# A change to a kernel

A Trainium2 kernel in Tile. Each change is traced through the code before it is run; then its result is given, and at the end why.

## The inputs

From the reference program:

~~~python
D_MODEL = 1024
BATCH = 1
SEQ = 256
DEPTH = 2
PLE_DIM = 256
BLOCK = 128
EPS = 1e-6
ROPE_THETA = 10000.0
MLA_HEADS = 8
MLA_Q_LORA = 384
MLA_KV_LORA = 256
MLA_NOPE = 64
MLA_ROPE = 32
MLA_V = 64
MLA_IN = MLA_Q_LORA + MLA_KV_LORA + MLA_ROPE
MLA_OUT = MLA_HEADS * MLA_V
DIFF_HEADS = 4
DIFF_QK = 64
DIFF_V = 2 * DIFF_QK
DIFF_QK_W = DIFF_HEADS * 2 * DIFF_QK
DIFF_IN = 2 * DIFF_QK_W + DIFF_HEADS * DIFF_V
DIFF_OUT = DIFF_HEADS * DIFF_V
SB_HEADS = 8
SB_DIM = 64
SB_W = SB_HEADS * SB_DIM
SB_IN = 3 * SB_W
SB_OUT = SB_W
D_IN = MLA_IN + DIFF_IN + SB_IN
N_BRANCH = 3
D_FF = 2816
kernel_name = "hybrid_mla_diff_stickbreak_macaron_ple"
~~~

The reference program's inputs, by name, type and shape:

~~~text
x: float32 [1, 256, 1024]
p: float32 [2, 1, 256, 256]
g_ffn1: float32 [2, 1024]
w1_a: float32 [2, 1024, 2816]
w3_a: float32 [2, 1024, 2816]
w2_a: float32 [2, 2816, 1024]
g_mix: float32 [2, 1024]
w_in: float32 [2, 1024, 3744]
g_cq: float32 [2, 384]
g_ckv: float32 [2, 256]
w_uq: float32 [2, 384, 768]
w_ukv: float32 [2, 256, 1024]
lambda_q1: float32 [2, 64]
lambda_k1: float32 [2, 64]
lambda_q2: float32 [2, 64]
lambda_k2: float32 [2, 64]
g_subln: float32 [2, 128]
w_o_mla: float32 [2, 512, 1024]
w_o_diff: float32 [2, 512, 1024]
w_o_sb: float32 [2, 512, 1024]
w_branch_gate: float32 [2, 1024, 3072]
w_out: float32 [2, 1024, 1024]
g_ffn2: float32 [2, 1024]
w1_b: float32 [2, 1024, 2816]
w3_b: float32 [2, 1024, 2816]
w2_b: float32 [2, 2816, 1024]
g_ple: float32 [2, 1024]
w_ple_gate: float32 [2, 1024, 1024]
w_ple_proj: float32 [2, 256, 1024]
g_final: float32 [1024]
~~~

## The kernel

This version passes the check below. Parts that the changes do not touch are left out, as marked.

~~~python
import math
from contextlib import ExitStack
import concourse.bass as bass
import concourse.tile as tile
from concourse import mybir
from concourse._compat import with_exitstack
F32 = mybir.dt.float32
F32R = mybir.dt.float32r
AF = mybir.ActivationFunctionType
ALU = mybir.AluOpType
PSUM = bass.MemoryType.PSUM
P = 128
L = 2
S = 256
TB = S // P
D = 1024
KT = D // P
FF = 2816
FC = 256
NFC = FF // FC
EPS = 1e-6
NEG = -1.0e30
MLA_H, DIFF_H, SB_H = 8, 4, 8
ROPE_T = 10000.0
SLOPE = [2.0 ** (-8.0 * (j + 1) / DIFF_H) for j in range(DIFF_H)]
U = 1024
@with_exitstack
def trunk(ctx: ExitStack, tc: tile.TileContext, a: dict, out: bass.AP):
    nc = tc.nc
    V, A, G, PE = nc.vector, nc.scalar, nc.gpsimd, nc.tensor
    cp = ctx.enter_context(tc.tile_pool(name="cp", bufs=1))
    wp = ctx.enter_context(tc.tile_pool(name="wp", bufs=1))
    sp = ctx.enter_context(tc.tile_pool(name="sp", bufs=6))
    ps = ctx.enter_context(tc.tile_pool(name="ps", bufs=2, space=PSUM))
    n_tile = [0]
    def nm(s):
        n_tile[0] += 1
        return f"{s}_{n_tile[0]}"
    def const(name, shape):
        t = cp.tile(shape, F32, tag=name, name=name)
        tc.keep_in_program_order(nc.sync.dma_start(t, a[name]))
        return t
    cp.tile([P, 96], F32, tag="pad", name="pad")
    xhi = cp.tile([P, TB, KT, P], F32R, tag="xhi", name="xhi")
    xlo = cp.tile([P, TB, KT, P], F32R, tag="xlo", name="xlo")
    h = [cp.tile([P, D], F32, tag=f"h{tb}", name=f"h{tb}") for tb in range(TB)]
    cp.tile([P, 32], F32, tag="pad2", name="pad2")
    A.preload_act_table_set("silu_and_others")
    gcol = cp.tile([P, L, 4, KT], F32, tag="gcol", name="gcol")
# ... lines 50 to 54 left out
    ones = cp.tile([P, P], F32, tag="ones", name="ones")
    G.memset(ones, 1.0)
    nones = cp.tile([P, P], F32R, tag="nones", name="nones")
    A.mul(nones, ones, -1.0)
    mhalf = cp.tile([P, 1], F32, tag="mhalf", name="mhalf")
    G.memset(mhalf, -0.5)
    def load(src, n=U, pool=None, step=U):
        raw = wp.tile([P, U], F32, tag="raw", name=nm("raw"), bufs=4)
        if pool is None:
            hi = wp.tile([P, U], F32R, tag="whi", name=nm("whi"), bufs=7)
            lo = wp.tile([P, U], F32R, tag="wlo", name=nm("wlo"), bufs=7)
        else:
            hi = pool.tile([P, U], F32R, tag="whi", name=nm("whi"), bufs=4)
            lo = pool.tile([P, U], F32R, tag="wlo", name=nm("wlo"), bufs=4)
        for i in range(0, n, step):
            c = slice(i, min(i + step, n))
            nc.sync.dma_start(raw[:, c], src[:, c])
            A.copy(hi[:, c], raw[:, c])
            V.tensor_tensor(out=lo[:, c], in0=raw[:, c], in1=hi[:, c].bitcast(F32), op=ALU.subtract)
        return hi, lo
    def split_w(w):
        hi = wp.tile([P, U], F32R, tag="whi", name=nm("whi"), bufs=7)
        lo = wp.tile([P, U], F32R, tag="wlo", name=nm("wlo"), bufs=7)
        split_T(w, hi, lo)
        return hi, lo
    def behind(ins, table):
        order = mybir.DependencyInfo(mybir.DependencyClass.NoSync, mybir.DependencyReason.DATA)
        tc.add_manual_dep(ins.ins, table.ins.name, order, reason="behind")
    def mm3(o, lhs, rhs, first, last, **more):
        PE.matmul(o, lhs[0], rhs[0], start=first, stop=False, **more)
        PE.matmul(o, lhs[0], rhs[1], start=False, stop=False, **more)
        PE.matmul(o, lhs[1], rhs[0], start=False, stop=last, **more)
    def bank(tag, bufs):
        return ps.tile([P, 512], F32, tag=tag, name=nm(tag), bufs=bufs)
    def bank_mm():
        return bank("mm", 2)
    def bank_tr():
        return bank("tr", 2)
    def bank_acc():
        return bank("acc", 4)
    def x_at(tb, kt):
        return xhi[:, tb, kt, :], xlo[:, tb, kt, :]
    def small(name, w=1):
        return sp.tile([P, w], F32, tag=f"sm{w}", name=nm(name), bufs=12)
    def scratch():
        return sp.tile([P, 512], F32, tag="xg", name=nm("xg"), bufs=2)
    def rsqrt_mean(ss, d):
        m = small("ms")
        G.tensor_scalar(out=m, in0=ss, scalar1=1.0 / d, scalar2=EPS, op0=ALU.mult, op1=ALU.add)
        r = sp.tile([P, 1], F32, tag="rr", name=nm("r"), bufs=24)
        G.tensor_tensor(out=r, in0=m, in1=mhalf, op=ALU.pow)
        return r
    def split_T(t, hi, lo):
        A.copy(hi, t)
        V.tensor_tensor(out=lo, in0=t, in1=hi.bitcast(F32), op=ALU.subtract)
    def split_g(src, hi, lo, g):
        A.activation(hi, src, AF.Copy, scale=g)
        V.scalar_tensor_tensor(
            out=lo, in0=src, scalar=g, in1=hi.bitcast(F32), op0=ALU.mult, op1=ALU.subtract,
        )
    def norm_T(tb, g):
        for n in range(2):
            t = bank_tr()
            for j in range(4):
                k = 4 * n + j
                PE.transpose(t[:, j * P : (j + 1) * P], h[tb][:, k * P : (k + 1) * P], ident)
            xg = scratch()
            x4 = xg.rearrange("p (j t) -> p j t", j=4)
            gb = g[:, 4 * n : 4 * n + 4, None].to_broadcast([P, 4, P])
            V.tensor_tensor(out=x4, in0=t.rearrange("p (j t) -> p j t", j=4), in1=gb, op=ALU.mult)
            split_T(x4, xhi[:, tb, 4 * n : 4 * n + 4, :], xlo[:, tb, 4 * n : 4 * n + 4, :])
    def norm_r(tb, cuts=(0, 512, D)):
        n = len(cuts) - 1
        ss = small("ss", n)
        for i in range(n):
            junk = sp.tile([P, 512], F32, tag="junk", name=nm("junk"), bufs=1)
            w = cuts[i + 1] - cuts[i]
            A.activation(junk[:, :w], h[tb][:, cuts[i] : cuts[i + 1]], AF.Square, accum_out=ss[:, i : i + 1])
        part = ss[:, 0:1]
        for i in range(1, n - 1):
            t = small("ss1")
            G.tensor_tensor(out=t, in0=part, in1=ss[:, i : i + 1], op=ALU.add)
            part = t
        t = small("ss1")
        G.tensor_scalar(out=t, in0=part, scalar1=1.0 / D, scalar2=EPS, op0=ALU.mult, op1=ALU.add)
        m = small("ms")
        G.tensor_scalar(out=m, in0=ss[:, n - 1 : n], scalar1=1.0 / D, scalar2=t, op0=ALU.mult, op1=ALU.add)
        rr = sp.tile([P, 1], F32, tag="rr", name=nm("r"), bufs=24)
        G.tensor_tensor(out=rr, in0=m, in1=mhalf, op=ALU.pow)
        return rr
    pend = []
    def settle():
        while pend:
            pend.pop()()
    def ffn(li, w13, w2, r, g, first=False, aside=None):
        nonlocal ident
        with tc.tile_pool(name=nm("fp"), bufs=3) as fp:
            def wtile():
                return fp.tile([P, U], F32, tag="wr", name=nm("wr"), bufs=12)
            def t512(name):
                return fp.tile([P, 512], F32, tag="t512", name=nm(name), bufs=5)
            if first:
                un0 = start(wtile)
            acc = []
            ffT = {}
            opened = {}
            prs = {}
            def up(c, un, bank, then=None):
                os = []
                for tb in range(TB):
                    o = bank()
                    for kt in range(KT):
                        w = [x[:, (kt % 2) * 512 : (kt % 2) * 512 + 512] for x in un[kt // 2]]
                        mm3(o, x_at(tb, kt), w, kt == 0, kt == KT - 1)
                        if kt == 1:
                            settle()
                    os.append(o)
                    if r is not None:
                        gated(c, tb, o, r[tb])
                    if tb == 0 and then is not None:
                        then()
                return os
            def up_unit(c, i, os):
                un = load(w13[li, c, i])
                if i == 0:
                    os.extend(bank_mm() for _ in range(TB))
                for tb in range(TB):
                    for kt in (2 * i, 2 * i + 1):
                        w = [x[:, (kt % 2) * 512 : (kt % 2) * 512 + 512] for x in un]
                        mm3(os[tb], x_at(tb, kt), w, kt == 0, kt == KT - 1)
                if i == 3:
                    for tb in range(TB):
                        gated(c, tb, os[tb], r[tb])
            def gated(c, tb, o, scale):
                act = fp.tile([P, FC], F32, tag="act", name=nm("act"), bufs=2)
                A.activation(act, o[:, :FC], AF.Silu, scale=scale)
                pr = fp.tile([P, FC], F32, tag="pr", name=nm("pr"), bufs=6)
                V.scalar_tensor_tensor(
                    out=pr, in0=o[:, FC:], scalar=scale, in1=act, op0=ALU.mult, op1=ALU.mult
                )
                prs[c, tb] = pr
            def turn(c):
                fhi = fp.tile([P, 2, S], F32R, tag="fhi", name=nm("fhi"), bufs=4)
                flo = fp.tile([P, 2, S], F32R, tag="flo", name=nm("flo"), bufs=4)
                ffT[c] = (fhi, flo)
                t = bank_tr()
                for tb in range(TB):
                    for j in range(2):
                        PE.transpose(
                            t[:, j * S + tb * P : j * S + (tb + 1) * P], prs[c, tb][:, j * P : (j + 1) * P], ident
                        )
                split_T(t.rearrange("p (j t) -> p j t", j=2), fhi, flo)
            def down(c, j, w, tb, n):
                kt = 2 * c + j
                f = [x[:, j, tb * P : (tb + 1) * P] for x in ffT[c]]
                mm3(acc[2 * tb + n], f, [x[:, n * 512 : (n + 1) * 512] for x in w], kt == 0, kt == 2 * NFC - 1)
            def down_unit(c, j):
                w = load(w2[li, 2 * c + j])
                for tb in range(TB):
                    for n in range(2):
                        down(c, j, w, tb, n)
            fx = {1: [x[:, 0, 0:4, :] for x in (xhi, xlo)], 2: [x[:, 0, 4:8, :] for x in (xhi, xlo)]}
            def x_forms():
                rho = small("rho")
                V.reciprocal(rho, r[0])
                V.tensor_tensor(out=rho, in0=rho, in1=r[1], op=ALU.mult)
                dg = scratch()[:, :P]
                V.tensor_scalar_mul(dg, ident, rho)
                o = bank_tr()
                PE.matmul(o[:, :P], ones, dg, start=True, stop=True)
                rb = fp.tile([P, P], F32, tag="rb", name=nm("rb"), bufs=1)
                A.copy(rb, o[:, :P])
                ts = [wtile() for _ in range(3)]
                a10, a11, a00, a01, s1 = [ts[i // 2][:, (i % 2) * 512 : (i % 2) * 512 + 512] for i in range(5)]
                yield
                def v4(t):
                    return t.rearrange("p (j t) -> p j t", j=4)
                def sub(out, a, b):
                    V.tensor_tensor(out=out, in0=a, in1=b, op=ALU.subtract)
                def quarter(t):
                    q = [fp.tile([P, 4, P], F32R, tag=f"q{i}", name=nm("q"), bufs=5) for i in range(2)]
                    split_T(v4(t), *q)
                    return q
                def whole(t, tb, n):
                    c = slice(4 * n, 4 * n + 4)
                    V.tensor_tensor(
                        out=v4(t), in0=xhi[:, tb, c, :].bitcast(F32), in1=xlo[:, tb, c, :].bitcast(F32), op=ALU.add
                    )
                    if tb:
                        V.tensor_tensor(out=v4(t), in0=v4(t), in1=rb[:, None, :].to_broadcast([P, 4, P]), op=ALU.mult)
                whole(a10, 1, 0)
                whole(a11, 1, 1)
                sub(s1, a10, a11)
                fx[5] = quarter(s1)
                yield
                whole(a00, 0, 0)
                whole(a01, 0, 1)
                sub(s1, s1, a00)
                V.tensor_tensor(out=a01, in0=a01, in1=s1, op=ALU.add)
                fx[3] = quarter(a01)
                yield
                fx[6] = quarter(s1)
                sub(a10, a00, a10)
                fx[7] = quarter(a10)
                fx[4] = quarter(a11)
                yield
            ORDER = (1, 2, 5, 3, 6, 7, 4)
            def pair(c, bank):
                t = {q: [wtile() for _ in range(2)] for q in "xywz"}
                fw = {}
                quarters = {"x": (0, 0), "y": (1, 0), "w": (0, 1), "z": (1, 1)}
                def at(q, u):
                    kh, nh = quarters[q]
                    return w13[li, c + nh, 2 * kh + u]
                def fetch(q):
                    for u in range(2):
                        nc.sync.dma_start(t[q][u], at(q, u))
                def add(q, other):
                    for u in range(2):
                        V.tensor_tensor(out=t[q][u], in0=t[q][u], in1=t[other][u], op=ALU.add)
                def plus(q, other):
                    for u in range(2):
                        nc.gpsimd.dma_start(t[q][u], at(other, u), accum_op=ALU.add)
                def form(i):
                    if i == 1:
                        add("x", "w")
                    elif i == 2:
                        add("x", "z")
                    elif i == 3:
                        plus("w", "z")
                    else:
                        add("y", "x")
                def make(i):
                    fw[i] = [split_w(w) for w in t[{1: "x", 2: "y", 5: "x", 3: "z", 6: "x", 7: "w", 4: "y"}[i]]]
                def product(o, i, start=False):
                    for kt in range(4):
                        m = [y[:, (kt % 2) * 512 : (kt % 2) * 512 + 512] for y in fw[i][kt // 2]]
                        mm3(o, [y[:, kt, :] for y in fx[i]], m, start and kt == 0, kt == 3, skip_group_check=True)
                def sum_(out, a, b, op=ALU.add):
                    V.tensor_tensor(out=out, in0=a, in1=b, op=op)
                def products():
                    o = bank()
                    product(o, 1, True)
                    m1 = t512("m1")
                    A.copy(m1, o)
                    yield
                    product(o, 2)
                    gated(c, 0, o, r[0])
                    yield
                    o = bank()
                    product(o, 5, True)
                    c5 = t512("c5")
                    A.copy(c5, o)
                    yield
                    product(o, 3)
                    v = t512("v")
                    A.copy(v, o)
                    yield
                    o = bank()
                    product(o, 6, True)
                    u2 = t512("u2")
                    sum_(u2, o, m1)
                    sum_(v, v, u2, ALU.subtract)
                    gated(c + 1, 0, v, r[0])
                    yield
                    product(o, 7)
                    sum_(m1, o, m1)
                    sum_(c5, c5, m1, ALU.subtract)
                    gated(c + 1, 1, c5, r[0])
                    yield
                    o = bank()
                    product(o, 4, True)
                    sum_(m1, o, m1)
                    gated(c, 1, m1, r[0])
                    yield
                return make, fetch, form, products()
            def block(now, plan, then=None):
                make, _, form, ps = now
                following = None
                k = 0
                for kind, *arg in plan:
                    if kind == "S":
                        if k < 6:
                            make(ORDER[k + 1])
                        if k < 4:
                            form((1, 2, 3, 4)[k])
                        if then is not None:
                            if k == 2:
                                following = pair(*then)
                                following[1]("x")
                            elif k == 3:
                                following[1]("y")
                            elif k == 4:
                                following[1]("w")
                            elif k == 5:
                                following[1]("z")
                            elif k == 6:
                                following[0](1)
                        next(ps)
                        k += 1
                    elif kind == "P":
                        up_unit(*arg, opened.setdefault(arg[0], []))
                    elif kind == "D":
                        down_unit(*arg)
                    elif kind == "F":
                        next(forms, None)
                    else:
                        turn(*arg)
                return following
            forms = x_forms()
            os0 = up(0, un0 if first else [load(w13[li, 0, i]) for i in range(4)], bank_mm)
            wg = pair(5, bank_tr)
            un = []
            for i in range(4):
                un.append(load(w13[li, 1, i]))
                if first and i < 2:
                    load_h(i)
                if not first and i > 0:
                    wg[1]("xyw"[i - 1])
            if first:
                ident = const("ident", [P, P])
                r = [norm_r(tb) for tb in range(TB)]
                for tb, o in enumerate(os0):
                    gated(0, tb, o, r[tb])
                for q in "xyw":
                    wg[1](q)
                up(1, un, bank_acc, lambda: next(forms))
            else:
                for _ in forms:
                    pass
                up(1, un, bank_mm)
            wg[1]("z")
            acc.extend(bank_acc() for _ in range(4))
            turn(0)
            wg[0](1)
            if first:
                later()
            wg = block(wg, [
                ("P", 2, 0), ("F",), ("S",), ("D", 0, 0), ("F",), ("S",), ("P", 2, 1), ("F",), ("S",),
                ("D", 0, 1), ("P", 2, 2), ("S",), ("T", 1), ("P", 2, 3), ("S",), ("P", 3, 0), ("S",),
                ("P", 3, 1), ("D", 1, 0), ("S",), ("T", 2),
            ], (7, bank_tr))
            wg = block(wg, [
                ("S",), ("P", 3, 2), ("T", 6), ("D", 1, 1), ("T", 5), ("S",), ("P", 3, 3), ("D", 2, 0), ("S",),
                ("P", 4, 0), ("D", 2, 1), ("S",), ("T", 3), ("P", 4, 1), ("D", 6, 0), ("S",), ("D", 6, 1),
                ("S",), ("D", 5, 0), ("S",),
            ], (9, bank_tr))
            if aside is not None:
                aside()
            block(wg, [
                ("S",), ("D", 5, 1), ("T", 8), ("P", 4, 2), ("T", 7), ("S",), ("D", 3, 0), ("P", 4, 3), ("S",),
                ("D", 3, 1), ("S",), ("D", 8, 0), ("S",), ("D", 8, 1), ("T", 4), ("S",), ("D", 7, 0), ("S",),
                ("D", 7, 1), ("T", 10),
            ])
            block((None, None, None, iter(())), [
                ("D", 4, 0), ("T", 9), ("D", 4, 1),
            ])
            un = {(c, j): load(w2[li, 2 * c + j]) for c in (9, 10) for j in range(2)}
            ro = []
            for tb in range(TB):
                for n in range(2):
                    for c, j in un:
                        down(c, j, un[c, j], tb, n)
                    hn = h[tb][:, n * 512 : (n + 1) * 512]
                    V.scalar_tensor_tensor(
                        out=hn, in0=acc[2 * tb + n], scalar=0.5, in1=hn, op0=ALU.mult, op1=ALU.add
                    )
                    if tb == 1 and n == 0:
                        norm_T(0, g)
                ro.append(norm_r(tb))
            pend.append(lambda: norm_T(1, g))
            return ro
    def mixer(li, r, g_next):
        with tc.tile_pool(name=nm("xp"), bufs=1) as xp, tc.tile_pool(name=nm("tp"), bufs=2) as tp:
            HALF = (slice(0, P), slice(P, 3 * P))
            TOK = (slice(0, P), slice(P, 2 * P))
            made = {}
            def make_rbc():
                rbc = xp.tile([P, S], F32, tag="rbc", name=nm("rbc"))
                o = bank_tr()
                for tb in range(TB):
                    dg = scratch()[:, :P]
                    V.tensor_scalar_mul(dg, ident, r[tb])
                    PE.matmul(o[:, TOK[tb]], ones, dg, start=True, stop=True)
                A.copy(rbc, o[:, :S])
                made["rbc"] = rbc
            def make_lam():
                dots = small("dots", 2)
                j64 = sp.tile([P, 64], F32, tag="j64", name=nm("j64"), bufs=2)
                for i in range(2):
                    V.tensor_tensor(out=j64, in0=lamv[:, li, 2 * i, :], in1=lamv[:, li, 2 * i + 1, :], op=ALU.mult)
                    V.reduce_sum(dots[:, i : i + 1], j64, axis=mybir.AxisListType.X)
                ex = small("ex", 2)
                A.activation(ex, dots, AF.Exp)
                lam = sp.tile([P, 1], F32, tag="lam", name=nm("lam"), bufs=2)
                lam_init = 0.8 - 0.6 * math.exp(-0.3 * li)
                V.scalar_tensor_tensor(
                    out=lam, in0=ex[:, 0:1], scalar=lam_init, in1=ex[:, 1:2], op0=ALU.add, op1=ALU.subtract
                )
                gs = sp.tile([P, 1], F32, tag="gs", name=nm("gs"), bufs=2)
                V.tensor_scalar_mul(gs, gsub[:, li : li + 1], 1.0 - lam_init)
                made["lam"], made["gs"] = lam, gs
            def qk_proj(base, name):
                t = made[name] = xp.tile([P, 8, S], F32, tag="w0" if base else "w2", name=nm(name))
                for i in range(8):
                    w = load(a["wqk"][li, base + i])
                    o = bank_mm()
                    for kt in range(KT):
                        wl = [x[:, kt * P : (kt + 1) * P] for x in w]
                        xr = [xhi[:, :, kt, :], xlo[:, :, kt, :]]
                        mm3(o[:, :S].rearrange("p (b t) -> p b t", b=TB), wl, xr, kt == 0, kt == KT - 1)
                    sc = 1.0 if i >= 4 else 0.125 if base else 0.125 / SLOPE[i]
                    V.scalar_tensor_tensor(
                        out=t[:, i, :], in0=o[:, :S], scalar=sc, in1=made["rbc"], op0=ALU.mult, op1=ALU.mult
                    )
                    yield 1
            def v_proj(i, name):
                v = made[name] = xp.tile([P, TB, 512], F32, tag="vA" if i else "vB", name=nm(name))
                un = [load(a["wv"][li, i, j]) for j in range(4)]
                for tb in range(TB):
                    o = bank_mm()
                    for kt in range(KT):
                        w = [x[:, (kt % 2) * 512 : (kt % 2) * 512 + 512] for x in un[kt // 2]]
                        mm3(o, x_at(tb, kt), w, kt == 0, kt == KT - 1)
                        if kt == 1:
                            settle()
                    A.mul(v[:, tb, :], o, r[tb])
                    yield 2
            def gates(b):
                if b == 2:
                    gl = xp.tile([P, 2, TB, 512], F32, tag="w1", name=nm("gate"))
                for n in range(2):
                    if b == 2:
                        gt = gl[:, n]
                    else:
                        gt = xp.tile([P, TB, 512], F32, tag="gate", name=nm("gate"), bufs=4)
                    made["gate", b, n] = gt
                    un = [load(a["wg"][li, b, n, j]) for j in range(4)]
                    for tb in range(TB):
                        o = bank_mm()
                        for kt in range(KT):
                            w = [x[:, (kt % 2) * 512 : (kt % 2) * 512 + 512] for x in un[kt // 2]]
                            mm3(o, x_at(tb, kt), w, kt == 0, kt == KT - 1)
                        A.mul(gt[:, tb, :], o, r[tb])
                        yield 2
            def squash(b):
                for n in range(2):
                    gt = made["gate", b, n]
                    behind(A.activation(gt, gt, AF.Sigmoid), made["table"])
            def proj_o(b, name):
                y = made[name]
                squash(b)
                if b == 0:
                    made["merged"] = xp.tile([P, TB, D], F32, tag="w0", name=nm("merged"))
                merged = made["merged"]
                for n in range(2):
                    c = slice(n * 512, (n + 1) * 512)
                    gt = made["gate", b, n]
                    un = [load(a["wo"][li, b, n, j]) for j in range(2)]
                    for tb in range(TB):
                        o = bank_mm()
                        for kt in range(4):
                            w = [x[:, (kt % 2) * 512 : (kt % 2) * 512 + 512] for x in un[kt // 2]]
                            mm3(o, [x[:, kt, TOK[tb]] for x in y], w, kt == 0, kt == 3)
                        mc = merged[:, tb, c]
                        if b == 0:
                            V.tensor_tensor(out=mc, in0=o, in1=gt[:, tb, :], op=ALU.mult)
                        else:
                            t = scratch()
                            V.tensor_tensor(out=t, in0=o, in1=gt[:, tb, :], op=ALU.mult)
                            V.tensor_tensor(out=mc, in0=mc, in1=t, op=ALU.add)
                        yield 1
            def turn_merged(n):
                for tb in range(TB):
                    t = bank_tr()
                    for j in range(4):
                        k = 4 * n + j
                        PE.transpose(
                            t[:, j * P : (j + 1) * P], made["merged"][:, tb, k * P : (k + 1) * P], ident,
                        )
                    split_T(
                        t.rearrange("p (j t) -> p j t", j=4),
                        xhi[:, tb, 4 * n : 4 * n + 4, :], xlo[:, tb, 4 * n : 4 * n + 4, :],
                    )
            def mla_down():
                un = [load(a["wz"][li, i], 672) for i in range(KT)]
                cq2 = tp.tile([P, 2, 384], F32, tag="t2", name=nm("cq"), bufs=1)
                made["mla"] = []
                os = [[bank_acc(), bank_acc()] for _ in range(TB)]
                for kt in range(KT):
                    for tb in range(TB):
                        for i, (b0, b1) in enumerate(((0, 384), (384, 672))):
                            w = [x[:, b0:b1] for x in un[kt]]
                            mm3(os[tb][i][:, : b1 - b0], x_at(tb, kt), w, kt == 0, kt == KT - 1)
                for tb, o in enumerate(os):
                    cq = cq2[:, tb, :]
                    A.mul(cq, o[0][:, :384], r[tb])
                    ck = tp.tile([P, 384], F32, tag="e", name=nm("ck"), bufs=4)[:, :288]
                    A.mul(ck, o[1][:, :288], r[tb])
                    junk = sp.tile([P, 512], F32, tag="junk", name=nm("junk"), bufs=1)
                    s = small("ssq", 2)
                    A.activation(junk[:, :384], cq, AF.Square, accum_out=s[:, 0:1])
                    A.activation(junk[:, :256], ck[:, :256], AF.Square, accum_out=s[:, 1:2])
                    made["mla"].append((cq, ck, rsqrt_mean(s[:, 0:1], 384), rsqrt_mean(s[:, 1:2], 256)))
            def mla_turn():
                cqT = [xp.tile([P, 4, S], F32R, tag=t, name=nm("cqT")) for t in ("yh1", "yl1")]
                ckT = [xp.tile([P, 2, S], F32R, tag=f"ckT{i}", name=nm("ckT")) for i in range(2)]
                made["cqT"], made["ckT"] = cqT, ckT
                for j in range(5):
                    t = bank_tr()
                    for tb in range(TB):
                        cq, ck = made["mla"][tb][:2]
                        src = cq[:, j * P : (j + 1) * P] if j < 3 else ck[:, (j - 3) * P : (j - 2) * P]
                        PE.transpose(t[:, TOK[tb]], src, ident)
                    hi, lo = [x[:, j % 3, :] for x in (cqT if j < 3 else ckT)]
                    split_g(t[:, :S], hi, lo, gmla[:, li, j : j + 1])
                    if j % 2:
                        yield
            def rope(dst, src, tb, nh):
                c, s = ropec[:, tb, None, :], ropes[:, tb, None, :]
                if nh > 1:
                    c, s = c.to_broadcast([P, nh, 32]), s.to_broadcast([P, nh, 32])
                t = tp.tile([P, MLA_H, 32], F32, tag="rt", name=nm("rt"), bufs=1)[:, :nh, :]
                V.tensor_tensor(out=t[:, :, 0:16], in0=src[:, :, 16:32], in1=s[:, :, 0:16], op=ALU.mult)
                V.tensor_tensor(out=t[:, :, 16:32], in0=src[:, :, 0:16], in1=s[:, :, 16:32], op=ALU.mult)
                V.tensor_tensor(out=dst, in0=src, in1=c, op=ALU.mult)
                V.tensor_tensor(out=dst, in0=dst, in1=t, op=ALU.add)
            def mla_up(tb):
                if tb == 0:
                    made["uq"] = [load(a["wuq"][li, i], 768) for i in range(3)]
                    made["ukv"] = [load(a["wukv"][li, i]) for i in range(2)]
                    for k, t in (("qT", "w0"), ("kT", "w1")):
                        made[k] = xp.tile([P, MLA_H, S], F32, tag=t, name=nm(k))[:96]
                    made["vA"] = xp.tile([P, TB, 512], F32, tag="vA", name=nm("vA"))
                _, ck, rq, rkv = made["mla"][tb]
                qf = tp.tile([P, MLA_H, 96], F32, tag="t0", name=nm("qf"), bufs=1)
# ... lines 591 to 597 left out
                kf = tp.tile([P, MLA_H, 96], F32, tag="t1", name=nm("kf"), bufs=1)
                kr = tp.tile([P, 1, 32], F32, tag="kr", name=nm("kr"), bufs=1)
# ... lines 600 to 611 left out
            def mla_heads(tb, part):
                for f, fT in (list(zip(made["qkf"], (made["qT"], made["kT"])))[part],):
                    for u in range(2):
                        t = bank_tr()
                        for j in range(4):
                            PE.transpose(t[:96, j * P : (j + 1) * P], f[:, 4 * u + j, :], ident)
                        src = t[:96, :].rearrange("p (j t) -> p j t", j=4)
                        if u == 0:
                            A.copy(fT[:, 4 * u : 4 * u + 4, TOK[tb]], src)
                        else:
                            A.copy(fT[:, 4 * u : 4 * u + 4, TOK[tb]], src)
            def scores(q, k):
                o = bank_acc()
                PE.matmul(o[:, 0:P], q[:, 0:P], k[:, 0:P], start=True, stop=True)
                PE.matmul(o[:, P : 3 * P], q[:, P : 2 * P], k, start=True, stop=True)
                return o
            def softmax_exp(o, bias, scale):
                e = tp.tile([P, 384], F32, tag="e", name=nm("e"), bufs=4)
                mx = small("mx", 2)
                for i, c in enumerate(HALF):
                    V.tensor_tensor_reduce(
                        out=e[:, c], in0=o[:, c], in1=bias[:, c], scale=1.0, scalar=-3.0e38,
                        op0=ALU.add, op1=ALU.max, accum_out=mx[:, i : i + 1],
                    )
                nmx = small("nmx", 2)
# ... lines 637 to 646 left out
            def transposed(e):
                t = bank_tr()
                for j in range(3):
                    PE.transpose(t[:, j * P : (j + 1) * P], e[:, j * P : (j + 1) * P], ident)
                eT = tp.tile([P, 384], F32, tag="eT", name=nm("eT"), bufs=3)
                made["copied"] = A.copy(eT, t[:, :384])
                return eT
            def av_T(o, rows, v, c, eT):
                vv = [v[:, tb, c] for tb in range(TB)]
                PE.matmul(o[rows, 0 : 2 * P], vv[0], eT[:, 0 : 2 * P], start=True, stop=False)
                PE.matmul(o[rows, P : 2 * P], vv[1], eT[:, 2 * P : 3 * P], start=False, stop=True)
            def mla_head(hh, y):
# ... lines 659 to 665 left out
                if hh % 2:
                    oy = bank_acc()
                    order = mybir.DependencyInfo(mybir.DependencyClass.Sync, mybir.DependencyReason.DATA)
                    for part, c in enumerate((slice(0, 2 * P), slice(2 * P, 3 * P))):
                        for i in range(2):
# ... lines 671 to 675 left out
                            if i == 0:
                                tc.add_manual_dep(ins.ins, made["copied", hh].ins.name, order, reason="side by side")
                    split_T(oy[:, :S], y[0][:, hh // 2, :], y[1][:, hh // 2, :])
            def diff_head(hh, y):
# ... lines 680 to 704 left out
                for tb in range(TB):
                    junk = sp.tile([P, 512], F32, tag="junk", name=nm("junk"), bufs=1)
# ... lines 707 to 709 left out
                yield
                t = bank_tr()
                for tb in range(TB):
                    PE.transpose(t[:, TOK[tb]], on[:, tb, :], ident)
# ... lines 714 to 719 left out
            def sb_pair(hp):
                W = 384
                qk, v = made["sqk"], made["vC"]
                x = tp.tile([P, 2, W], F32, tag="t0", name=nm("sx"), bufs=1)
# ... lines 724 to 729 left out
                for i in range(2):
                    V.tensor_tensor(out=x[:, i, :], in0=os[i][:, :W], in1=masks, op=ALU.add)
                t = tp.tile([P, 2, W], F32, tag="t1", name=nm("st"), bufs=1)
                A.activation(t, x, AF.Abs)
                A.activation(t, t, AF.Exp, scale=-1.0)
                A.activation(t, t, AF.Ln, bias=1.0)
                lb = tp.tile([P, 2, W], F32, tag="t2" if hp % 2 else "t3", name=nm("slb"), bufs=1)
                V.scalar_tensor_tensor(out=lb, in0=x, scalar=0.0, in1=t, op0=ALU.min, op1=ALU.subtract)
                V.scalar_tensor_tensor(out=x, in0=x, scalar=0.0, in1=t, op0=ALU.max, op1=ALU.add)
                xs = []
                for i in range(2):
                    xs.append([tp.tile([P, W], F32R, tag="e", name=nm("sxs"), bufs=4) for _ in range(2)])
                    split_T(x[:, i, :], *xs[i])
                yield
                for i in range(2):
                    o = bank_acc()
                    for j, xx in enumerate(xs[i]):
                        PE.matmul(o[:, :W], tri, xx, start=j == 0, stop=False)
                        PE.matmul(o[:, P : 2 * P], nones, xx[:, 2 * P : W], start=False, stop=j == 1)
                    V.tensor_tensor(out=lb[:, i, :], in0=o[:, :W], in1=lb[:, i, :], op=ALU.add)
                    tc.keep_in_program_order(A.activation(lb[:, i, :], lb[:, i, :], AF.Exp))
                if hp == SB_H // 2 - 1:
                    made["table"] = tc.keep_in_program_order(A.preload_act_table_set("sigmoid_and_others"))
                yield
                oy = bank_tr()
                for i in range(2):
                    hh = 2 * hp + i
                    av_T(oy, slice(64 * i, 64 * i + 64), v, slice(64 * hh, 64 * hh + 64), lb[:, i, :])
                if hp == 0:
                    yy = xp.tile([P, 8, S], F32R, tag="w2", name=nm("yC"))
                    made["yC"] = yy[:, 0:4, :], yy[:, 4:8, :]
                split_T(oy[:, :S], *[t[:, hp, :] for t in made["yC"]])
            def chain(*gs):
                for g in gs:
                    yield from g
            def fill(g, n):
                while n > 0:
                    k = next(g, None)
                    if k is None:
                        return
                    n -= k
            def pipeline(heads, g, n):
                live, heads = [], list(heads)
                while live or heads:
                    live = [x for x in live if next(x, 0) is None]
                    if heads:
                        live.append(heads.pop(0))
                        next(live[-1])
                    fill(g, n.pop(0) if len(n) > 1 else n[0])
            y0 = made["yA"] = [xp.tile([P, 4, S], F32R, tag=t, name=nm("yA")) for t in ("yh0", "yl0")]
# ... lines 780 to 801 left out
            y1 = made["yB"] = [xp.tile([P, 4, S], F32R, tag=t, name=nm("yB")) for t in ("yh1", "yl1")]
# ... lines 803 to 813 left out
            def half(o, un, tb, part, hook=None):
                for kt in range(4 * part, 4 * part + 4):
                    w = [x[:, (kt % 2) * 512 : (kt % 2) * 512 + 512] for x in un[kt // 2]]
                    mm3(o, x_at(tb, kt), w, kt == 0, kt == KT - 1)
                    if hook is not None and kt == 2:
                        hook()
            os = [bank_acc() for _ in range(TB)]
            for part in range(2):
                for tb in range(TB):
                    half(os[tb], wo, tb, part)
                    if part:
                        V.tensor_tensor(out=h[tb][:, 0:512], in0=os[tb], in1=h[tb][:, 0:512], op=ALU.add)
                if part == 0:
                    turn_merged(1)
            ro = []
            un = [load(a["wout"][li, 1, j]) for j in range(4)]
            for tb in range(TB):
                o = bank_acc()
                half(o, un, tb, 0, (lambda: norm_T(0, g_next)) if tb else None)
                half(o, un, tb, 1)
                V.tensor_tensor(out=h[tb][:, 512:D], in0=o, in1=h[tb][:, 512:D], op=ALU.add)
                ro.append(norm_r(tb))
            pend.append(lambda: norm_T(1, g_next))
            return ro
    def ple_in(li, pool):
        pT = [pool.tile([P, 2, S], F32R, tag=f"pT{i}", name=nm("pT")) for i in range(2)]
        praw = scratch().rearrange("p (j t) -> p j t", j=2)
        nc.sync.dma_start(praw, a["pT"][li])
        split_T(praw, *pT)
        return pT
    def ple(li, r, g_next, pT):
        last = g_next is None
        with tc.tile_pool(name=nm("pp"), bufs=1) as pp:
            tc.keep_in_program_order(A.preload_act_table_set("sigmoid_and_others"))
            pe = pp.tile([P, TB, D], F32, tag="pe", name=nm("pe"))
# ... lines 849 to 857 left out
            def part(tb, n, c0, c1, un, hook=None):
                o = bank_mm()[:, : c1 - c0]
                for kt in range(KT):
                    w = [x[:, (kt % 2) * 512 + c0 : (kt % 2) * 512 + c1] for x in un[kt // 2]]
                    mm3(o, x_at(tb, kt), w, kt == 0, kt == KT - 1)
                    if hook is not None and kt == 4:
                        hook()
                sg = pp.tile([P, 512], F32, tag="sg", name=nm("sg"), bufs=2)[:, : c1 - c0]
                A.activation(sg, o, AF.Sigmoid, scale=r[tb])
                c = slice(n * 512 + c0, n * 512 + c1)
                V.tensor_tensor(out=sg, in0=sg, in1=pe[:, tb, c], op=ALU.mult)
                V.tensor_tensor(out=h[tb][:, c], in0=h[tb][:, c], in1=sg, op=ALU.add)
            if not last:
                ro = []
                for n in range(2):
# ... lines 873 to 879 left out
            gf = pp.tile([P, D], F32, tag="gf", name="gf")
            nc.scalar.dma_start(gf, a["gf"].to_broadcast([P, D]))
            uns = [[load(a["wpg"][li, n, j], pool=pp if n else None) for j in range(4)] for n in range(2)]
            for tb in range(TB):
                part(tb, 0, 0, 512, uns[0])
                o = pp.tile([P, D], F32, tag="of", name=nm("of"), bufs=2)
                hg = pp.tile([P, 512], F32, tag="hg", name=nm("hg"))
# ... lines 887 to 898 left out
                )
                nc.sync.dma_start(out[tb * P : (tb + 1) * P, 512:D], o[:, 512:D])
    def start(wtile):
        warm = bank_tr()
        for i in range(10):
            PE.matmul(warm[:, :P], ones, ones, start=i == 0, stop=i == 9)
        un = []
        for k in range(0, KT, 2):
            hi = wp.tile([P, U], F32R, tag="whi", name=nm("whi"), bufs=7)
            lo = wp.tile([P, U], F32R, tag="wlo", name=nm("wlo"), bufs=7)
            for j in range(2):
                t = wtile()[:, : S + 512]
                nc.sync.dma_start(t, a["xw"][:, k + j, :])
                src = t[:, :S].rearrange("p (b t) -> p b t", b=TB)
                xh, xl = xhi[:, :, k + j, :], xlo[:, :, k + j, :]
# ... lines 914 to 925 left out
    def load_h(tb):
        tc.keep_in_program_order(nc.sync.dma_start(h[tb], a["x"][tb * P : (tb + 1) * P, :]))
    def later():
        nonlocal gmla, gsub, ropec, ropes, lamv, maskm, biasd, masks, tri
        gmla, gsub, ropec, ropes, lamv, maskm, biasd, masks, t = [const(*x) for x in late]
        tri = cp.tile([P, P], F32R, tag="trir", name="trir")
        A.copy(tri, t)
    ident = gmla = gsub = ropec = ropes = lamv = maskm = biasd = masks = tri = None
    r = None
    for li in range(L):
        g = [gcol[:, li, j, :] for j in range(4)]
        r = ffn(li, a["w13a"], a["w2a"], r, g[1], first=li == 0)
        r = mixer(li, r, g[2])
        with tc.tile_pool(name=nm("pi"), bufs=1) as pi:
# ... lines 940 to 942 left out
def _layout(i):
# ... lines 944 to 949 left out
    def tiles(w, kk, ncol):
        l, k, n = w.shape
        w = w.reshape(l, k // (P * kk), kk, P, n // ncol, ncol)
        return c(w.transpose(0, 4, 1, 3, 2, 5).reshape(l, n // ncol, k // (P * kk), P, kk * ncol))
# ... lines 954 to 970 left out
    o["wo"] = tiles(wo, 2, 512).reshape(L, 3, 2, 2, P, U)
    o["wg"] = tiles(f["w_branch_gate"], 2, 512).reshape(L, 3, 2, 4, P, U)
    o["wout"] = tiles(f["w_out"], 2, 512)
    o["wpg"] = tiles(f["w_ple_gate"], 2, 512)
# ... lines 975 to 1001 left out
def kernel(**inputs):
# ... lines 1003 to 1007 left out
    for name, v in _layout(inputs).items():
        arrays[f"in_{name}"] = v
        aps[name] = nc.dram_tensor(f"in_{name}", list(v.shape), mybir.dt.from_np(v.dtype), kind="ExternalInput").ap()
    out = nc.dram_tensor("out_0", [S, D], F32, kind="ExternalOutput").ap()
# ... lines 1012 to 1016 left out
~~~

## The check

Each version is built for the chip and then run in the instruction-level simulator with its race detector on. The run must end, and the outputs must be finite and agree with the reference within bounds. A version can fail by a data race, a semaphore race, a deadlock, NaN or inf, wrong values, a read of memory that it has not written, or a refusal by the build. The simulator fills memory that was never written with NaN and refuses most reads of bytes that still belong to an earlier tile. Tile gives a tile its slot at its first write; tiles of one tag take their slots in the order in which the code first writes them, while other ready work may be reordered; a deadlock over slots is found when the kernel is built.

## Change 1, to the kernel above

~~~diff
--- before.py
+++ after.py
@@ -266,9 +266,12 @@
                 def at(q, u):
                     kh, nh = quarters[q]
                     return w13[li, c + nh, 2 * kh + u]
+                fetched = set()
                 def fetch(q):
                     for u in range(2):
-                        nc.sync.dma_start(t[q][u], at(q, u))
+                        if q not in fetched:
+                            nc.sync.dma_start(t[q][u], at(q, u))
+                    fetched.add(q)
                 def add(q, other):
                     for u in range(2):
                         V.tensor_tensor(out=t[q][u], in0=t[q][u], in1=t[other][u], op=ALU.add)
@@ -328,16 +331,18 @@
                     gated(c, 1, m1, r[0])
                     yield
                 return make, fetch, form, products()
-            def block(now, plan, then=None):
-                make, _, form, ps = now
+            def block(now, plan, then=None, lead=0):
+                make, fetch, form, ps = now
                 following = None
                 k = 0
                 for kind, *arg in plan:
                     if kind == "S":
+                        if k == lead:
+                            form(1)
                         if k < 6:
                             make(ORDER[k + 1])
-                        if k < 4:
-                            form((1, 2, 3, 4)[k])
+                        if 0 < k < 4:
+                            form(k + 1)
                         if then is not None:
                             if k == 2:
                                 following = pair(*then)
@@ -358,6 +363,8 @@
                         down_unit(*arg)
                     elif kind == "F":
                         next(forms, None)
+                    elif kind == "Q":
+                        fetch(*arg)
                     else:
                         turn(*arg)
                 return following
@@ -376,24 +383,23 @@
                 r = [norm_r(tb) for tb in range(TB)]
                 for tb, o in enumerate(os0):
                     gated(0, tb, o, r[tb])
-                for q in "xyw":
-                    wg[1](q)
+                wg[1]("x")
                 up(1, un, bank_acc, lambda: next(forms))
             else:
                 for _ in forms:
                     pass
                 up(1, un, bank_mm)
-            wg[1]("z")
+                wg[1]("z")
             acc.extend(bank_acc() for _ in range(4))
             turn(0)
             wg[0](1)
+            wg = block(wg, [
+                ("P", 2, 0), ("Q", "y"), ("F",), ("S",), ("D", 0, 0), ("Q", "w"), ("F",), ("S",), ("P", 2, 1),
+                ("Q", "z"), ("F",), ("S",), ("D", 0, 1), ("P", 2, 2), ("S",), ("T", 1), ("P", 2, 3), ("S",),
+                ("P", 3, 0), ("S",), ("P", 3, 1), ("D", 1, 0), ("S",), ("T", 2),
+            ], (7, bank_tr), int(first))
             if first:
                 later()
-            wg = block(wg, [
-                ("P", 2, 0), ("F",), ("S",), ("D", 0, 0), ("F",), ("S",), ("P", 2, 1), ("F",), ("S",),
-                ("D", 0, 1), ("P", 2, 2), ("S",), ("T", 1), ("P", 2, 3), ("S",), ("P", 3, 0), ("S",),
-                ("P", 3, 1), ("D", 1, 0), ("S",), ("T", 2),
-            ], (7, bank_tr))
             wg = block(wg, [
                 ("S",), ("P", 3, 2), ("T", 6), ("D", 1, 1), ("T", 5), ("S",), ("P", 3, 3), ("D", 2, 0), ("S",),
                 ("P", 4, 0), ("D", 2, 1), ("S",), ("T", 3), ("P", 4, 1), ("D", 6, 0), ("S",), ("D", 6, 1),
~~~

### Trace

1. The hunks, in order.
 - `pair`: a set `fetched` and a guard in `fetch(q)`. A second fetch of a quarter emits no DMA. Touches the `wr` tiles `t[q][u]`.
 - `block`: new argument `lead=0`. `form(1)` is issued when `k == lead`, before `make(ORDER[k + 1])`. `form(k + 1)` is issued when `0 < k < 4`. Touches the `wr`, `whi` and `wlo` tiles.
 - `block`: new plan entry `"Q"`, which calls `fetch(*arg)`.
 - `ffn`, first layer: the loop over `"xyw"` becomes `wg[1]("x")`.
 - `ffn`: `wg[1]("z")` moves into the `else` branch.
 - `ffn`: the first plan gains `("Q", "y")`, `("Q", "w")`, `("Q", "z")` and is called with `int(first)`. `later()` now comes after that block.

2. The `fetched` guard. The name is added after the loop over `u`, so on a first call both `u = 0` and `u = 1` load: `if q not in fetched:` is true both times. The set is created inside `pair`, so the pairs at 5, 7 and 9 each hold their own. A repeat call emits nothing. This closes.

3. The schedule of `block` with `lead=0` (every `ffn` call but the first, and the later blocks). Before the first S, `make(1)` has split `x` (either `wg[0](1)` or `following[0](1)` at `k == 6`).
 - k=0: `form(1)` gives x += w, then `make(2)` splits y. Earlier code had these two swapped, on different tiles (x, w against y), so no value changes.
 - k=1: `make(5)` splits x + w, then `form(2)` gives x += z.
 - k=2: `make(3)` splits z, then `form(3)` accumulates z into w.
 - k=3: `make(6)` splits x + w + z, then `form(4)` gives y += x.
 - k=4 and k=5: `make(7)` on w, `make(4)` on y.
 The formulas of the passing code are kept. In those `ffn` calls the quarters x, y, w come from `wg[1]("xyw"[i - 1])` and z from the `else` branch, all ahead of the block, and the three Q entries are then no-ops. In the later blocks `following[1]` fetches x, y, w, z at k = 2, 3, 4, 5 of the block before. This path closes.

4. The last `block` call has `(None, None, None, iter(()))`. Its unpacking still has four names, and its plan holds no S and no Q, so `form` and `fetch` are never called as None. This closes.

5. The schedule with `lead=1` (the first block of the first `ffn` call, in layer 0). Before the block only `wg[1]("x")` has run, and `wg[0](1)` splits x. Then, entry by entry:
 - `("P", 2, 0)`, `("Q", "y")`: y is loaded. `("F",)`: the second part of `x_forms`, giving `fx[5]`.
 - first `("S",)`, k=0: `k == lead` is false. `make(2)` splits y, which was loaded just above. `0 < k` is false, so no form. Product 1 needs `fw[1]`, present.
 - `("D", 0, 0)`, `("Q", "w")`: w is loaded. `("F",)`: `fx[3]`.
 - second `("S",)`, k=1: `k == lead`, so `form(1)` gives x += w, with w loaded. `make(5)` splits x + w. Then `if 0 < k < 4: form(k + 1)` calls `form(2)`.

6. Question: is z written when `form(2)` reads it? `form(2)` is `add("x", "z")`, that is `in1=t[other][u]` with other = "z" for u = 0 and 1. The writers of `t["z"]` in layer 0 must be found.
 - `wg[1]("z")` after `up(1, ...)` is now only under `else`, which the first `ffn` call, in layer 0, does not take.
 - The loop over `"xyw"` never held z, and it is gone.
 - `plus("w", "z")` takes z from DRAM through `at(other, u)` and writes w, not the z tile.
 - `("Q", "z")` stands after `("P", 2, 1)`, which comes after the second `("S",)`. It is read by the next S, at k=2.
 So the two VectorE adds into x at k=1 are issued by the code before any instruction has written `t["z"][0]` or `t["z"][1]`. The read precedes the write in program order, and a dependency tracker that works from access history sees a later DMA as a write after this read, so it cannot supply the value. The question does not close: this is a read of a tile nobody has written.

7. What the read meets. A tile gets its slot at its first write, and z has none at that point. Its bytes are therefore not its own: unwritten memory or bytes of another `wr` tile, of which the reused `xw` staging tiles from `start` are candidates. The slot choice rests on lines partly left out in `start`, but on either branch the bytes are not z. Since x then feeds `make(6)` at k=3 and `form(4)` at the same step, products 6 and 4 would lack z even if the read were let through. The lateness of the Q entry by one S step does not depend on timing.

8. The order of `wr` slots in layer 0. `start` takes 8 tiles (k = 0, 2, 4, 6, two each). Then x takes 2, y takes 2, which fills 12. The `x_forms` tiles `ts[0]` and `ts[2]` are written at the first F, w at the second Q, `ts[1]` at the second F, z at the third Q. These reuse the slots of `start`, whose readers are issued earlier. At k=2 of the block `following[1]("x")` needs two more: 8 quarters of pair 5 plus 3 `ts` tiles make 11 live, and the third F, the last part of `x_forms`, is issued before that S, so the `ts` slots can be released. No cycle appears here.

9. The move of `later()`. It writes `gmla, gsub, ropec, ropes, lamv, maskm, biasd, masks, tri`. Within the block the calls are `make`, `form`, `fetch`, `pair`, `products`, `up_unit`, `down_unit`, `turn`, `forms`; of these only `ident` is used as a constant, and it is set earlier by `const("ident", [P, P])`. The mixer, which uses the rest, comes after `ffn`. This closes.

10. The `gated` calls in the products use `r[0]` and `r[1]`, computed in layer 0 ahead of the block. Product order and PSUM banks are unaltered by the diff. `fx[5]` is ready before product 5 at k=2 and `fx[3]` before product 3 at k=3. This closes.

11. Weighing. One fault was found, certain on every schedule: in layer 0 at k=1 `add("x", "z")` reads both z tiles before `("Q", "z")` has loaded them. Wrong values or NaN would only be what follows if that read were allowed; the read itself comes first. The forecast is a failure by a read of memory that was never written as that tile, whether noticed at the build or in the simulator.

Verdict before the run: it reads memory that it has not written, or goes out of bounds (chance of passing: 3 in 100).

### Result

The version read memory that it had not written, or went out of bounds.

~~~text
RuntimeError: Attempt to read data for sbuf tensor wr_27_208 (id: 36) accessed memory that's potentially conflicting with
  - wr_14_132 (line 153, id: 25)
~~~

## Trying a fix

Step 6 found this fault. Counting the `nm` calls in layer 0 makes `wr_27` the tile `t["z"][0]` of `pair(5, bank_tr)`, likely with `wr_14` a staging tile of `start`, since lines there are left out. `("Q", "z")` has to precede the second `("S",)`.

~~~diff
--- before.py
+++ after.py
@@ -395,6 +395,6 @@
             wg[0](1)
             wg = block(wg, [
-                ("P", 2, 0), ("Q", "y"), ("F",), ("S",), ("D", 0, 0), ("Q", "w"), ("F",), ("S",), ("P", 2, 1),
-                ("Q", "z"), ("F",), ("S",), ("D", 0, 1), ("P", 2, 2), ("S",), ("T", 1), ("P", 2, 3), ("S",),
+                ("P", 2, 0), ("Q", "y"), ("F",), ("S",), ("D", 0, 0), ("Q", "w"), ("F",), ("Q", "z"), ("S",),
+                ("P", 2, 1), ("F",), ("S",), ("D", 0, 1), ("P", 2, 2), ("S",), ("T", 1), ("P", 2, 3), ("S",),
                 ("P", 3, 0), ("S",), ("P", 3, 1), ("D", 1, 0), ("S",), ("T", 2),
             ], (7, bank_tr), int(first))
~~~

Both z tiles are now loaded before `form(2)` at k=1 reads them, and `form(1)` still finds w loaded. The order of first writes in tag `wr` stays w, `ts[1]`, z. Eight tiles of the pair and three of `x_forms` make 11 of 12 slots, and the third F still precedes the fetch of pair 7. The remaining risk is a second fault, such as a slot deadlock, that the build error hid; it looks small. Chance of passing: 90 in 100.

The patched version passed the check.

The run confirms that the new order passes, with no slot deadlock and with `later()` behind the block; the patched version was not run on a chip. The patch cures the fault and gives up only part of the delay: z is queued one step earlier, ahead of `("P", 2, 1)`. The forecast's "that the build error hid" is false: it is the simulator that refuses such a read. The staging tile's origin, marked likely, rested on left-out lines of `start`. So did the count that makes `wr_27` the tile `t["z"][0]`, since it takes those lines to hold no `nm` call.

## Why change 1 failed

The rule that decides is that a tile must be written before a VectorE add reads it; it comes from the check's text and the code. Before the change, `wg[1]("z")` stood ahead of the block in both layers, which protected `add("x", "z")` at k=1. A chip would be harmed too, by the code: the add would sum stale bytes into x, feeding `make(6)` and `form(4)` (not run).

The trace in hindsight. Step 6 decided it. Step 10 is false in one statement, without bearing on the verdict: it says that the `gated` calls in the products use `r[0]` and `r[1]`, but all four pass `r[0]`; `r[1]` enters the products only through `rho` in `x_forms`. Step 8's "8 quarters" are the eight tiles of four quarters; its count of 11 stands.

Step 7 left two kinds of bytes open; the message names another `wr` tile. By step 8's order of first writes, counted on, z would come 18th, after eight staging tiles, x two, y two, `ts[0]` and `ts[2]`, w two and `ts[1]`. With 12 buffers that reuses the slot of the sixth staging tile. Step 7's staging candidate and step 8's "whose readers are issued earlier" rest partly on left-out lines of `start`.

The patched version keeps that order of first writes, and its pass bears out steps 8 and 9: no cycle over slots, and no harm from the later `later()`.

To carry over. When loads are moved from before a loop into the loop's plan, number the steps and check, for every operand of each step, that its load stands before that step, on every path where an old up-front load was removed.
